# A change to a kernel

A Trainium2 kernel in Tile. Each change is traced through the code before it is run; then its result is given, and at the end why.

## The inputs

From the reference program:

~~~python
D_MODEL = 1024
BATCH = 1
SEQ = 512
DEPTH = 2
GRID_W = 64
CTX_LEN = 256
N_EVEN = (DEPTH + 1) // 2
N_ODD = DEPTH // 2
HEAD_DIM = 64
BLK = 128
A_HEADS = 4
A_DIM = 128
A_WIDTH = A_HEADS * A_DIM
A_CHUNK = 64
B_HEADS = 8
B_KV = 2
B_WIN = 128
C_HEADS = 8
C_KV = 2
D_HEADS = 8
NA_ROWS = 8
NA_COLS = 16
MIX_WIDTH = A_WIDTH + B_HEADS * HEAD_DIM
D_FF = 2816
ROPE_THETA = 10000.0
EPS = 1e-6
NEG = -1e30
EVEN_SPLITS = (A_WIDTH, A_WIDTH, A_WIDTH, A_WIDTH, 4 * A_HEADS, B_HEADS * HEAD_DIM, B_KV * HEAD_DIM, B_KV * HEAD_DIM)
ODD_SPLITS = (C_HEADS * HEAD_DIM, C_KV * HEAD_DIM, C_KV * HEAD_DIM, D_HEADS * HEAD_DIM, D_HEADS * HEAD_DIM, D_HEADS * HEAD_DIM)
EVEN_COLS = sum(EVEN_SPLITS)
ODD_COLS = sum(ODD_SPLITS)
kernel_name = 'hybrid_mlstm_swa_gqa_natten_prefix'
f32 = jnp.float32
_drawn_inputs = setup_inputs
def setup_inputs(seed: int = 0) -> dict:
    key = jax.random.key(seed)
    ks = jax.random.split(key, 24)
    nrm = lambda k, shape, s: jax.random.normal(k, shape, f32) * s
    D = D_MODEL
    gk = jax.random.split(ks[13], 4)
    mlstm_gate_b = jnp.concatenate([
        nrm(gk[0], (N_EVEN, A_HEADS), 0.1),
        3.0 + 3.0 * jax.random.uniform(gk[1], (N_EVEN, A_HEADS), f32),
        nrm(gk[2], (N_EVEN, A_HEADS), 0.1),
        3.0 + 3.0 * jax.random.uniform(gk[3], (N_EVEN, A_HEADS), f32)], axis=-1)
    return {
        'x': nrm(ks[0], (BATCH, SEQ, D), 1.0),
        'c': nrm(ks[1], (BATCH, D), 1.0),
        'ctx': nrm(ks[2], (BATCH, CTX_LEN, D), 1.0),
        'c_ctx': nrm(ks[3], (D,), 1.0),
        'ada_w': nrm(ks[4], (DEPTH, D, 6 * D), 0.3 * D ** -0.5),
        'ada_b': nrm(ks[5], (DEPTH, 6 * D), 0.02),
        'norm_g': 1.0 + nrm(ks[6], (DEPTH, 2, D), 0.02),
        'w_out': nrm(ks[7], (DEPTH, MIX_WIDTH, D), MIX_WIDTH ** -0.5),
        'ffn_up': nrm(ks[8], (DEPTH, D, 2 * D_FF), D ** -0.5),
        'ffn_conv_w': nrm(ks[9], (DEPTH, 3, 2 * D_FF), 3 ** -0.5),
        'ffn_conv_b': nrm(ks[10], (DEPTH, 2 * D_FF), 0.02),
        'ffn_down': nrm(ks[11], (DEPTH, D_FF, D), D_FF ** -0.5),
        'even_w_in': nrm(ks[12], (N_EVEN, D, EVEN_COLS), D ** -0.5),
        'mlstm_gate_b': mlstm_gate_b,
        'mlstm_head_g': 1.0 + nrm(ks[14], (N_EVEN, A_WIDTH), 0.02),
        'swa_qk_g': 1.0 + nrm(ks[15], (N_EVEN, 2, HEAD_DIM), 0.02),
        'swa_sink': nrm(ks[16], (N_EVEN, B_HEADS), 0.5),
        'odd_w_in': nrm(ks[17], (N_ODD, D, ODD_COLS), D ** -0.5),
        'gqa_qk_g': 1.0 + nrm(ks[18], (N_ODD, 2, HEAD_DIM), 0.02),
        'na_qk_g': 1.0 + nrm(ks[19], (N_ODD, 2, HEAD_DIM), 0.02),
        'na_rpb': nrm(ks[20], (N_ODD, D_HEADS, 2 * NA_ROWS - 1, 2 * NA_COLS - 1), 0.5),
    }
def setup_inputs(seed=0):
    import zlib
    import numpy as np
    out = dict(_drawn_inputs(seed))
    spreads = {}
    factors = {'norm_g': 8.0,
     'ffn_conv_b': 8.0,
     'mlstm_head_g': 8.0,
     'swa_qk_g': 8.0,
     'swa_sink': 8.0,
     'gqa_qk_g': 8.0,
     'na_qk_g': 8.0,
     'na_rpb': 8.0}
    for name, (base, spread) in spreads.items():
        noise = np.random.default_rng([zlib.crc32(name.encode()), seed]).standard_normal(out[name].shape)
        drawn = base * np.exp(spread * noise) if base else spread * noise
        out[name] = jnp.asarray(drawn.astype(out[name].dtype))
    for name, factor in factors.items():
        out[name] = (out[name] * factor).astype(out[name].dtype)
    return out
~~~

## The kernel

This version passes the check below. Parts that the changes do not touch are left out, as marked.

~~~python
from contextlib import ExitStack
import concourse.bass as bass
import concourse.tile as tile
from concourse import mybir
F32 = mybir.dt.float32
F32R = mybir.dt.float32r
I32 = mybir.dt.int32
AF = mybir.ActivationFunctionType
ALU = mybir.AluOpType
AX = mybir.AxisListType
PSUM = bass.MemoryType.PSUM
DRAM = bass.MemoryType.DRAM
P = 128
KT = 8
LAT = 512
CTX = 256
TOK = LAT + CTX
NLT = LAT // P
NTT = TOK // P
DFF_T = 22
NEG = -1e30
EPS = 1e-6
GROUPS = ((0, 8), (8, 15), (15, 22))
# ... lines 24 to 26 left out
BF = (2, 1, 1, 1, 3, 2)
PACE1, PACE, WP = 2.2, 2.5, 0.55
AHEAD = 2
PVUP = 300
MP = ((1, 2), (1, 3), (1, 4), (1, 5))
ORDER = mybir.DependencyInfo(mybir.DependencyClass.NoSync, mybir.DependencyReason.DATA)
AFTER = mybir.DependencyInfo(mybir.DependencyClass.Sync, mybir.DependencyReason.DATA)
class Net:
    def __init__(self, tc, ctx, d, out, dbg=None):
# ... lines 36 to 38 left out
        self.cst = en(tc.tile_pool(name="cst", bufs=1))
        self.res = en(tc.tile_pool(name="res", bufs=1))
        self.stg = en(tc.tile_pool(name="stg", bufs=1))
        self.dram = en(tc.tile_pool(name="dram", bufs=1, space=DRAM))
        self.ps = en(tc.tile_pool(name="ps", bufs=1, space=PSUM))
# ... lines 44 to 50 left out
    def n(self, s):
        self.uid += 1
        return f"{s}_{self.uid}"
    def pool(self, name, es, bufs=1, side=None):
        return es.enter_context(self.tc.tile_pool(name=name, bufs=bufs, reuse_waits="tile", side=side))
    def psum(self, tag, cols=512):
        bufs = {"s": 2, "t": 2, "mm": 1, "o": 1}[tag]
        return self.ps.tile([P, 1024 if tag == "s" else 512], F32, tag=tag, bufs=bufs, name=self.n(tag))
    def mmps(self):
        self.mmi += 1
        return self.psum(self.mmtags[self.mmi % len(self.mmtags)])
    def show(self, name, ap):
        if self.dbg and name in self.dbg:
            self.nc.sync.dma_start(self.dbg[name], ap)
    def load(self, name, shape, src):
        t = self.cst.tile(shape, F32, name=name)
        self.nc.sync.dma_start(t, src)
        return t
    def constants0(self):
        nc, d, cst = self.nc, self.d, self.cst
        self.cT = self.load("cT", [P, KT, 2], d["cT"])
        self.adab = self.load("adab", [P, 2, 48], d["adab"])
        self.normg = self.load("normg", [P, 4, KT], d["normg"])
        self.ident = cst.tile([P, P], F32, name="ident")
        nc.gpsimd.memset(self.ident, 1.0)
        nc.gpsimd.affine_select(self.ident, self.ident, pattern=[[1, P]], base=0, channel_multiplier=-1,
                                compare_op=ALU.is_equal, fill=0.0)
        self.pick = cst.tile([P, 2, 2], F32, name="pick")
        v = self.ident.rearrange("p (a q x) -> p a q x", a=2, q=2)[:, :, :, 0:2]
        nc.vector.tensor_tensor(self.pick, v[:, 0], v[:, 1], op=ALU.add)
        self.ones = cst.tile([P, 1], F32, name="ones")
        nc.gpsimd.memset(self.ones, 1.0)
        self.sc = cst.tile([P, KT, 32], F32, name="sc")
        nc.vector.memset(self.sc, 0.0)
        nc.scalar.activation(self.sc[:, :, 0:2], self.cT, AF.Silu)
        self.mod = [cst.tile([P, 48, 2], F32, name=f"mod{l}") for l in range(2)]
        self.avec = [[cst.tile([P, KT, 2], F32, name=f"avec{l}{i}") for i in range(2)] for l in range(2)]
    def constants(self):
        nc, d, load = self.nc, self.d, self.load
        self.headg = load("headg", [P, 4], d["headg"])
        self.gateb = load("gateb", [P, 16], d["gateb"].to_broadcast([P, 16]))
        self.sink = load("sink", [P, 8], d["sink"].to_broadcast([P, 8]))
        self.qkg = load("qkg", [P, 3, 2, 64], d["qkg"].to_broadcast([P, 384]).rearrange("p (a b c) -> p a b c", a=3, b=2))
        self.convw = load("convw", [P, 2, 3, 44], d["convw"])
        self.convb = load("convb", [P, 2, 44], d["convb"])
        self.cos = load("cos", [P, NLT, 64], d["cos"])
        self.sin = load("sin", [P, NLT, 64], d["sin"])
    def rsqrt(self, pool, ss, n, scale):
        nc = self.nc
        ms = pool.tile([P, n], F32, tag="rs_ms", bufs=2, name=self.n("ms"))
        y = pool.tile([P, n], F32, tag="rs_y", bufs=2, name=self.n("y"))
        t = pool.tile([P, n], F32, tag="rs_t", bufs=2, name=self.n("rt"))
        nc.vector.tensor_scalar(ms, ss, scale, EPS, op0=ALU.mult, op1=ALU.add)
        yi = y.bitcast(I32)
        nc.vector.tensor_scalar(yi, ms.bitcast(I32), 1, None, op0=ALU.logical_shift_right)
        nc.vector.tensor_scalar(yi, yi, -1.0, float(0x5F3759DF), op0=ALU.mult, op1=ALU.add)
        for _ in range(3):
            nc.vector.tensor_tensor(t, y, y, op=ALU.mult)
            nc.vector.scalar_tensor_tensor(t, t, -0.5, ms, op0=ALU.mult, op1=ALU.mult)
            nc.vector.scalar_tensor_tensor(y, t, 1.5, y, op0=ALU.add, op1=ALU.mult)
        return y
    def raw(self):
        return self.stg.tile([P, 1024], F32, tag="raw", bufs=WR, name=self.n("raw"))
    def wchunk(self, src, cols, keep=None):
        nc = self.nc
        raw = self.raw()
        new = keep or (lambda tag: self.stg.tile([P, 1024], F32R, tag=tag, bufs=WH, name=self.n(tag)))
        hi, lo = new("whi"), new("wlo")
        self.lead = nc.sync.dma_start(raw[:, :cols], src).ins.name
        nc.scalar.activation(hi[:, :cols], raw[:, :cols], AF.Copy)
        nc.gpsimd.tensor_tensor(lo[:, :cols], raw[:, :cols], hi[:, :cols], op=ALU.subtract)
        self.due = self.due + self.pace if self.work else 0.0
        while self.work and self.due >= 1.0:
            self.due -= 1.0
            self.step()
        return hi, lo
    def step(self):
        try:
            next(self.work[0])
        except StopIteration:
            self.work.pop(0)
    def flush(self):
        while self.work:
            self.step()
    def mm3(self, W, streams):
        nc = self.nc
        nk = len(W)
        for k, (wh, wl) in enumerate(W):
            for ps, hh, hl in streams:
                nc.tensor.matmul(ps, wh, hh(k), start=(k == 0), stop=False, skip_group_check=True)
            for ps, hh, hl in streams:
                nc.tensor.matmul(ps, wh, hl(k), start=False, stop=False, skip_group_check=True)
            for ps, hh, hl in streams:
                nc.tensor.matmul(ps, wl, hh(k), start=False, stop=(k == nk - 1), skip_group_check=True)
    def ada_round(self, l, r, pool, tag="o"):
        nc, d = self.nc, self.d
        acc = self.psum(tag)
        for k in range(KT):
            for h in range(2):
                raw = self.raw()
                dma = nc.sync.dma_start(raw, d["ada"][l, r, k, h])
                self.tc.add_manual_dep(dma.ins, self.lead, ORDER)
                for q in (2 * h, 2 * h + 1):
# ... lines 154 to 157 left out
        sb = pool.tile([P, 512], F32, tag="ada", bufs=1, name=self.n("adasb"))
        nc.vector.tensor_copy(sb, acc)
        tp = self.psum("t")
        for i in range(4):
            nc.tensor.transpose(tp[:, i * P:(i + 1) * P], sb[:, i * P:(i + 1) * P], self.ident)
        nc.vector.tensor_tensor(
            self.mod[l][:, r * 16:(r + 1) * 16, :].rearrange("p (q i) s -> p q i s", q=4),
            tp.rearrange("p (i q x) -> p q i x", q=4, x=32)[:, :, :, 0:2],
            self.adab[:, l, r * 16:(r + 1) * 16].rearrange("p (q i) -> p q i", q=4).unsqueeze(3).to_broadcast([P, 4, 4, 2]),
            op=ALU.add)
# ... lines 168 to 173 left out
    def ada_load(self, j, pool):
        raws = []
        for g in range(2):
            raw = pool.tile([P, 1024], F32, tag="raw0", bufs=RB0, name=self.n("raw")) if g else self.raw()
            self.nc.sync.dma_start(raw, self.d["ada0"][j, g].rearrange("p k c -> p (k c)"))
            raws.append(raw)
        return raws
    def ada_first(self, j, raws, pool):
        nc = self.nc
        acc = self.psum("t")
        for k in range(KT):
            for q in range(2):
                r = 64 * (k % 2) + 32 * q
                nc.tensor.matmul(acc[r:r + 32, :P], self.sc[:, k, :], raws[k // 4][:, (k % 4) * 256 + q * P:(k % 4) * 256 + q * P + P],
                                 start=(k < 2), stop=(k >= KT - 2), skip_group_check=True)
        sb = pool.tile([P, P], F32, tag="ada0", bufs=2, name=self.n("ada0"))
        nc.vector.tensor_copy(sb, acc[:, :P])
        tp = self.psum("t")
        nc.tensor.matmul(tp[:, 0:4], sb, self.pick.rearrange("p q s -> p (q s)"), start=True, stop=True)
        nc.vector.tensor_tensor(self.mod[0][:, 0:16, :].rearrange("p (a j) s -> p a j s", a=2)[:, :, j, :],
                                tp[:, 0:4].rearrange("p (q s) -> p q s", s=2),
                                self.adab[:, 0, 0:16].rearrange("p (a j) -> p a j", a=2)[:, :, j].unsqueeze(2).to_broadcast([P, 2, 2]),
                                op=ALU.add)
        nc.vector.tensor_scalar(self.avec[0][0][:, j, :], self.mod[0][:, 8 + j, :], 1.0, self.normg[:, 0, j:j + 1],
                                op0=ALU.add, op1=ALU.mult)
    def modcol(self, l, part, j, s):
        return self.mod[l][:, part * 8 + j, s:s + 1]
    def sq_acc(self, pool, acc, x, first, pool_add=False):
        nc = self.nc
        if first:
            nc.scalar.activation(acc, x, AF.Square)
        else:
            n = x.shape[-1]
            sq = pool.tile([P, 512], F32, tag="sq", bufs=self.nb[0], name=self.n("sq"))
            nc.scalar.activation(sq[:, :n], x, AF.Square)
            (nc.gpsimd if pool_add else nc.vector).tensor_tensor(acc, acc, sq[:, :n], op=ALU.add)
    def norm_stat(self, pool, *accs, tags=("t", "t")):
        nc = self.nc
        tp = self.psum(tags[0])
        at, nt = [], 0
        for acc, n in accs:
            at.append(nt)
            for t in range(n // P):
                nc.tensor.matmul(tp[:, nt:nt + 1], acc[:, t * P:(t + 1) * P], self.ones, start=True, stop=True)
                nt += 1
        y = self.rsqrt(pool, tp[:, :nt], nt, 1.0 / 1024)
        rbs = []
        for (acc, n), t0 in zip(accs, at):
            bp = self.psum(tags[1])
            for t in range(n // P):
                nc.tensor.matmul(bp[:, t * P:(t + 1) * P], y[:, t0 + t:t0 + t + 1].to_broadcast([P, P]), self.ident, start=True, stop=True)
            rb = pool.tile([P, 512], F32, tag="rb", bufs=2, name=self.n("rb"))
            nc.scalar.activation(rb[:, :n], bp[:, :n], AF.Copy)
            rbs.append(rb)
        return rbs
    def norm_tile(self, pool, l, i, j, X, rb, t0, n, s, hh, hl, o0):
        nc = self.nc
        tm = pool.tile([P, 512], F32, tag="ntmp", bufs=self.nb[1], name=self.n("ntmp"))
        a, b, c = tm[:, :n], X[:, j, t0:t0 + n], rb[:, :n]
        if (l, i, n) == (1, 0, LAT):
            a, b, c = a.rearrange("p (c r) -> p r c", r=8), b.rearrange("p (r c) -> p r c", r=8), c.rearrange("p (r c) -> p r c", r=8)
        nc.vector.scalar_tensor_tensor(a, b, self.avec[l][i][:, j, s:s + 1], c, op0=ALU.mult, op1=ALU.mult)
        sh = self.modcol(l, 3 * i, j, s)
        nc.scalar.activation(hh[:, j, o0:o0 + n], tm[:, :n], AF.Identity, bias=sh)
        nc.vector.scalar_tensor_tensor(hl[:, j, o0:o0 + n], tm[:, :n], sh, hh[:, j, o0:o0 + n], op0=ALU.add, op1=ALU.subtract)
    def norm_apply(self, pool, l, i, X, acc, t0, n, s, hh, hl, o0):
        rb, = self.norm_stat(pool, (acc, n))
        for j in range(KT):
            self.norm_tile(pool, l, i, j, X, rb, t0, n, s, hh, hl, o0)
    def htiles(self):
        r = self.res
        return (r.tile([P, KT, LAT], F32R, tag="hlh", name=self.n("hlh")), r.tile([P, KT, LAT], F32R, tag="hll", name=self.n("hll")),
                r.tile([P, KT, CTX], F32R, tag="hch", name=self.n("hch")), r.tile([P, KT, CTX], F32R, tag="hcl", name=self.n("hcl")))
    def chunks(self, blk, ncols, ksplit, keep=None):
        W = []
        for (k0, k1) in ksplit:
            hi, lo = self.wchunk(blk[:, k0:k1, :].rearrange("p k c -> p (k c)"), (k1 - k0) * ncols, keep)
            for k in range(k1 - k0):
                W.append((hi[:, k * ncols:(k + 1) * ncols], lo[:, k * ncols:(k + 1) * ncols]))
        return W
    def gemm_set(self, W, ncols, ts, H, evac):
        nc = self.nc
        for k in range(KT):
            for t, ps in ts:
                hh, hl, o = (H[0], H[1], t * P) if t < NLT else (H[2], H[3], (t - NLT) * P)
                a, b = hh[:, k, o:o + P], hl[:, k, o:o + P]
                nc.tensor.matmul(ps[:, :ncols], a, W[k][0], start=(k == 0), stop=False, skip_group_check=True)
                nc.tensor.matmul(ps[:, :ncols], a, W[k][1], start=False, stop=False, skip_group_check=True)
                nc.tensor.matmul(ps[:, :ncols], b, W[k][0], start=False, stop=(k == KT - 1), skip_group_check=True)
        for t, ps in ts:
            evac(t, ps[:, :ncols])
    def gemm_tok(self, blk, ncols, ksplit, tiles, H, evac):
        W = self.chunks(blk, ncols, ksplit)
        for t in tiles:
            self.gemm_set(W, ncols, [(t, self.mmps())], H, evac)
    def wide(self):
        s2 = [self.psum("s") for _ in range(2)]
        return [(t, s2[t // 2][:, t % 2 * 512:t % 2 * 512 + 512]) for t in range(NLT)]
    K2 = ((0, 4), (4, 8))
    def gate_rows(self, GI, GF, pool, cols):
        nc = self.nc
        NC = NTT
        def row(nm, zero=False):
            t = pool.tile([64, TOK], F32, name=self.n(nm))
            if zero:
                nc.gpsimd.memset(t, 0.0)
            return t
# ... lines 281 to 293 left out
        nc.vector.scalar_tensor_tensor(az, zs, -1.0, zs, op0=ALU.mult, op1=ALU.max)
        nc.scalar.activation(az, az, AF.Exp, scale=-1.0)
        nc.scalar.activation(az, az, AF.Ln, bias=1.0)
        nc.vector.scalar_tensor_tensor(zs, zs, 0.0, az, op0=ALU.min, op1=ALU.subtract)
        F, B = slice(0, 4), slice(32, 36)
# ... lines 299 to 304 left out
        def small(nm):
            t = pool.tile([64, NC], F32, name=self.n(nm))
            nc.vector.memset(t, 0.0)
            return t
# ... lines 309 to 325 left out
        M = cm
        dM = self.dram.tile([64, TOK], F32, name="dM")
        nc.sync.dma_start(dM, M)
        dD = self.dram.tile([1, 64 * NC], F32, name="dD")
        nc.sync.dma_start(dD.rearrange("o (p c) -> (o p) c", c=NC), dec)
        dbc = cols["pool"].tile([P, 64 * NC], F32, name="dbc")
# ... lines 332 to 334 left out
        nc.vector.tensor_tensor(az, b, M, op=ALU.add)
        nc.scalar.activation(az, az, AF.Exp, scale=-1.0)
        nc.vector.tensor_tensor(ch(kp), ch(a), bc(ml), op=ALU.subtract)
        nc.scalar.activation(kp, kp, AF.Exp)
        col = cols["pool"].tile([P, 4, NC, 2, 4], F32, name="gcols")
        for i, q in enumerate((a, zs, az, kp)):
            tp = self.psum("t")
            for c in range(NC):
                nc.tensor.transpose(tp[:, c * 64:(c + 1) * 64], q[:, c * P:(c + 1) * P], self.ident[:64, :64])
            nc.vector.tensor_copy(col[:, i], tp[:, :64 * NC].rearrange("p (c d x) -> p c d x", d=2, x=32)[:, :, :, 0:4])
        cols.update(col=col, dbc=dbc, dM=dM)
    def mlstm_head(self, h, qT, kT, V, hs, ss, pool, cols):
# ... lines 347 to 349 left out
        for d in range(2):
            r = 32 * d + h
            m = pool.tile([P, NTT, P], F32, tag="Mb", bufs=BF[0], name=self.n("Mb"))
# ... lines 353 to 357 left out
        kt = pool.tile([P, NTT, P], F32, tag="kt", bufs=BF[1], name=self.n("kt"))
        for g0, g1 in ((0, 4), (4, 6)):
            tp = self.psum("t")
            for c in range(g0, g1):
                nc.tensor.transpose(tp[:, (c - g0) * P:(c - g0 + 1) * P], kT[:, h, c * P:(c + 1) * P], self.ident)
            nc.scalar.activation(kt[:, g0:g1, :].rearrange("p c x -> p (c x)"), tp[:, :(g1 - g0) * P], AF.Copy)
        C = pool.tile([P, 2, NTT, 129], F32, tag="C", bufs=BF[2], name=self.n("C"))
        for d, order in ((0, (4, 5, 0, 1, 2, 3)), (1, (5, 4, 3, 2, 1, 0))):
            kw = pool.tile([P, NTT, P], F32, tag="kw", bufs=BF[3], name=self.n("kw"))
            nc.gpsimd.tensor_tensor(kw, kt, col[:, 3, :, d, h].unsqueeze(2).to_broadcast([P, NTT, P]), op=ALU.mult)
            for i, c in enumerate(order[:-1]):
                U = self.psum("t")
# ... lines 370 to 376 left out
        for c in (4, 5, 0, 1, 2, 3):
# ... lines 378 to 380 left out
            W = pool.tile([P, 2, P], F32, tag="W", bufs=BF[4], name=self.n("W"))
            for d in range(2):
                nc.scalar.activation(W[:, d], Mb[d][:, c], AF.Exp, scale=-1.0, bias=col[:, 0, c, d, h:h + 1])
            nc.vector.tensor_tensor(W, W, St[:, :P].unsqueeze(1).to_broadcast([P, 2, P]), op=ALU.mult)
            ps = self.psum("s").rearrange("p (d x) -> p d x", d=2)
            num = pool.tile([P, 2, 129], F32, tag="num", bufs=BF[5], name=self.n("num"))
            for d in range(2):
                inter = c != (4, 5)[d]
                nc.tensor.matmul(ps[:, d, 0:129], W[:, d], V[:, c, h, :], start=True, stop=True)
                if inter:
                    nc.tensor.matmul(ps[:, d, 129:258], qT[:, h, sl], C[:, d, c, :], start=True, stop=True)
                    nc.scalar.activation(num[:, d], ps[:, d, 129:258], AF.Identity, scale=col[:, 1, c, d, h:h + 1])
                    nc.vector.tensor_tensor(num[:, d], num[:, d], ps[:, d, 0:129], op=ALU.add)
                else:
                    nc.vector.tensor_copy(num[:, d], ps[:, d, 0:129])
            dn = pool.tile([P, 2], F32, tag="dn", bufs=2, name=self.n("dn"))
# ... lines 397 to 400 left out
            nc.vector.scalar_tensor_tensor(hs[:, c, h, :], num[:, 1, :P], dn[:, 1:2], num[:, 0, :P], op0=ALU.mult, op1=ALU.add)
            nc.scalar.activation(num[:, 0, :P], hs[:, c, h, :], AF.Square, accum_out=ss[:, c, h:h + 1])
    def rope_tables(self, pool, which, i, sq=0.125):
        nc = self.nc
# ... lines 405 to 417 left out
    def g_scaled(self, pool, which, i, sq=0.125):
        g = pool.tile([P, 64], F32, name=self.n("gq"))
        self.nc.vector.tensor_scalar(g, self.qkg[:, which, i, :], sq if i == 0 else 1.0, None, op0=ALU.mult)
        return g
    def qk_norm(self, pool, X, nt, nh, g, rope, tmp=None):
# ... lines 423 to 426 left out
        ss = pool.tile([P, nt * nh], F32, tag="qss", bufs=2, name=self.n("qss"))
        for t in range(nt):
            sq = tmp(pool)
            nc.scalar.activation(sq[:, :w], X[:, t, :], AF.Square)
            nc.vector.tensor_reduce(ss[:, t * nh:(t + 1) * nh], hv(sq[:, :w]), axis=AX.X, op=ALU.add)
        y = self.rsqrt(pool, ss, nt * nh, 1.0 / 64)
        for t in range(nt):
            x = hv(X[:, t, :])
            nc.vector.tensor_tensor(x, x, y[:, t * nh:(t + 1) * nh].unsqueeze(2).to_broadcast([P, nh, 64]), op=ALU.mult)
            if rope is None and g is None:
                continue
            if rope is None or t >= NLT:
                nc.gpsimd.tensor_tensor(x, x, g.unsqueeze(1).to_broadcast([P, nh, 64]), op=ALU.mult)
            else:
                gc, gs = rope
                rt = tmp(pool)
                rv = rt[:, :w].rearrange("p (h b f e) -> p h b f e", b=2, f=2, e=16)
                xv = X[:, t, :].rearrange("p (h b f e) -> p h b f e", b=2, f=2, e=16)
                gv = gs[:, t, :].rearrange("p (b f e) -> p b f e", b=2, f=2)
# ... lines 446 to 449 left out
                nc.vector.tensor_tensor(x, x, gc[:, t, :].unsqueeze(1).to_broadcast([P, nh, 64]), op=ALU.mult)
                nc.vector.tensor_tensor(X[:, t, :], X[:, t, :], rt[:, :w], op=ALU.add)
    def move(self, out, in_):
        self.moved = self.nc.sync.dma_start(out.bitcast(F32), in_.bitcast(F32)).ins.name
    def stacks(self, pool, X, c0, nt, tag, swapped, bufs=2, rev=False, g=None):
        nc = self.nc
        n = nt * P
        new = lambda: pool.tile([P, n], F32R, tag=tag, bufs=bufs, name=self.n(tag))
        T = [new(), new()]
        L = [new(), new()] if swapped else [pool.tile([P, TOK], F32R, tag="stL", bufs=1, name=self.n("stL"))[:, :n]] * 2
        for g0 in range(0, nt, 4):
            g1 = min(nt, g0 + 4)
            tp = self.psum("t")
            for t in range(g0, g1):
                nc.tensor.transpose(tp[:, (t - g0) * P:(t - g0 + 1) * P], X[:, t, c0:c0 + P], self.ident)
            src = tp[:, :(g1 - g0) * P]
            if rev:
                src = src[:, ::-1]
            c = lambda t: t[:, n - g1 * P:n - g0 * P] if rev else t[:, g0 * P:g1 * P]
            if g is not None:
                nc.scalar.activation(c(T[0]), src, AF.Copy, scale=g)
            else:
                nc.scalar.activation(c(T[0]), src, AF.Copy)
            if g is None:
                nc.vector.tensor_tensor(c(L[0]), src, c(T[0]), op=ALU.subtract)
            else:
                nc.vector.scalar_tensor_tensor(c(L[0]), src, g, c(T[0]), op0=ALU.mult, op1=ALU.subtract)
        A, B = slice(0, 64), slice(64, 128)
# ... lines 478 to 485 left out
    def probs(self, pool, Pt, src, mx, n, m=None, sign=1.0):
        nc = self.nc
        m = m or n
        sm = pool.tile([P, 1], F32, tag="sm", bufs=6, name=self.n("sm"))
        nc.scalar.activation(Pt[:, :m], src, AF.Exp, bias=mx, scale=sign, accum_out=sm)
        nc.vector.reciprocal(sm, sm)
        nc.gpsimd.tensor_scalar(Pt[:, :n], Pt[:, :n], sm, 0.0, op0=ALU.mult, op1=ALU.add)
    def ptile(self, pool):
        return pool.tile([P, self.maxn + self.padn], F32, tag="P", bufs=self.pbufs, name=self.n("P"))
    def turn(self, pool, Pts, nb):
# ... lines 496 to 498 left out
        for e in range(2):
            PT = pool.tile([P, self.maxn // P, P], F32, tag="PT", bufs=PTB, name=self.n("PT"))
            for g0 in range(0, nb, step):
                tp = self.psum("t")
                g1 = min(nb, g0 + step)
                for b in range(g0, g1):
                    nc.tensor.transpose(tp[:, (b - g0) * P:(b - g0 + 1) * P], Pts[e][:, b * P:(b + 1) * P], self.ident)
                dst = PT[:, g0:g1, :].rearrange("p b x -> p (b x)")
                if g0 == 0 and e < self.pve:
                    c = nc.vector.tensor_copy(dst, tp[:, :(g1 - g0) * P])
                else:
                    c = nc.scalar.activation(dst, tp[:, :(g1 - g0) * P], AF.Copy)
                copies.append(c.ins.name)
            PTs.append(PT)
        return PTs, copies
    def pvs(self, jobs):
        nc = self.nc
        first = True
        with self.tc.high_priority(offset=PVUP):
            for (PTs, _), keys, vcol, o in jobs:
                nb = len(keys)
                for b, kt in enumerate(keys):
                    for e in range(2):
                        m = nc.tensor.matmul(o[64 * e:64 * e + 64, :], vcol(kt, e), PTs[e][:, b, :],
                                             start=(b == 0), stop=(b == nb - 1), skip_group_check=True)
                        if first:
                            for (_, copies), *_ in jobs:
                                for c in copies:
                                    self.tc.add_manual_dep(m.ins, c, AFTER)
                            first = False
    def mix_out(self, ps, n, hi, lo):
        self.nc.scalar.activation(hi, ps[:, :n], AF.Copy)
        self.nc.vector.tensor_tensor(lo, ps[:, :n], hi, op=ALU.subtract)
    def start(self, X, H, pool, ev_gate, room):
        nc, d = self.nc, self.d
        self.constants0()
        raws, W = {}, []
        for k0 in range(0, KT, 2):
            nc.sync.dma_start(X[:, k0:k0 + 2, :LAT], d["xT"][:, k0:k0 + 2, :])
        raws[0] = self.ada_load(0, pool)
        for k0 in range(0, KT, 4):
            nc.sync.dma_start(X[:, k0:k0 + 4, LAT:], d["ctxT"][:, k0:k0 + 4, :])
        for (k0, k1) in ((0, 3), (3, 6), (6, 8)):
            hi, lo = self.wchunk(d["wg"][:, k0:k1, :].rearrange("p k c -> p (k c)"), (k1 - k0) * 272)
            W += [(hi[:, k * 272:(k + 1) * 272], lo[:, k * 272:(k + 1) * 272]) for k in range(k1 - k0)]
        def ada(j):
            if j < KT:
                self.ada_first(j, raws[j] if j in raws else self.ada_load(j, pool), pool)
        sums = [[room[:, 2 * i + h].rearrange("p a b -> p (a b)")[:, :n] for h in range(2)] for i, n in enumerate((LAT, CTX))]
        rbs = []
        for i, (a, b) in enumerate(((0, LAT), (LAT, TOK))):
            got = set()
            for j in range(KT):
                h = int(i == 0 and j in (1, 3))
                self.sq_acc(pool, sums[i][h], X[:, j, a:b], h not in got, h)
                got.add(h)
            if len(got) > 1:
                nc.vector.tensor_tensor(sums[i][0], sums[i][0], sums[i][1], op=ALU.add)
            rbs += self.norm_stat(pool, (sums[i][0], b - a), tags=(("t", "t"), ("mm", "o"))[i])
        for j in range(AHEAD):
            ada(j)
        s2 = [self.psum("s") for _ in range(2)]
        banks = [b[:, o:o + 272] for b in s2 for o in (0, 512)] + [self.psum("mm")[:, :272], self.psum("o")[:, :272]]
        for j in range(KT):
            ada(j + AHEAD)
            for (t0, n, s) in ((0, LAT, 0), (LAT, CTX, 1)):
                self.norm_tile(pool, 0, 0, j, X, rbs[s], t0, n, s, H[2 * s], H[2 * s + 1], 0)
            for t in range(NTT):
                hh, hl, o = (H[0], H[1], t * P) if t < NLT else (H[2], H[3], (t - NLT) * P)
                a, b = hh[:, j, o:o + P], hl[:, j, o:o + P]
                nc.tensor.matmul(banks[t], a, W[j][0], start=(j == 0), stop=False, skip_group_check=True)
                nc.tensor.matmul(banks[t], a, W[j][1], start=False, stop=False, skip_group_check=True)
                nc.tensor.matmul(banks[t], b, W[j][0], start=False, stop=(j == KT - 1), skip_group_check=True)
        self.constants()
        for t in range(NTT):
            ev_gate(t, banks[t])
    def even_mixer(self, es):
        nc, d = self.nc, self.d
        outer = self.pool("l0", es)
        kv = outer.tile([P, NTT, 256], F32, name="kv")
        bq = outer.tile([P, NTT, 512], F32, name="bq")
        hs = outer.tile([P, NTT, 4, P], F32, name="hs")
        ss = outer.tile([P, NTT, 4], F32, name="ss")
        ms = ExitStack()
        mp = self.pool("ml", ms)
        cols = {"pool": mp}
        rs = ExitStack()
        rp = self.pool("rows", rs)
        GI = rp.tile([P, NTT, 64], F32, name="GI")
        GF = rp.tile([P, NTT, 64], F32, name="GF")
        nc.gpsimd.memset(GI, 0.0)
        nc.gpsimd.memset(GF, 0.0)
        def ev_gate(t, ps):
            nc.scalar.activation(kv[:, t, :], ps[:, 16:272], AF.Copy)
            pv = ps[:, 0:16].rearrange("p (d g h) -> p d g h", d=2, g=2)
            gb = self.gateb.rearrange("p (d g h) -> p d g h", d=2, g=2)
            for g, G in enumerate((GI, GF)):
                nc.vector.tensor_tensor(G[:, t, :].rearrange("p (d x) -> p d x", d=2)[:, :, 0:4], pv[:, :, g, :], gb[:, :, g, :],
                                        op=ALU.add)
        X = self.res.tile([P, KT, TOK], F32, tag="xt", name="x0")
        H = self.htiles()
# ... lines 600 to 605 left out
        qk = self.res.tile([P, 2, 4, TOK], F32, tag="xt", name="qk")
        hp = self.pool("mlh", ms)
        V = hp.tile([P, NTT, 4, 129], F32, name="V")
        nc.gpsimd.memset(V[:, :, :, 128], 1.0)
# ... lines 610 to 612 left out
        def fm(i, h):
            hi, lo = self.wchunk(d["wqk"][4 * i + h].rearrange("p k c -> p (k c)"), 1024)
            W = [(hi[:, k * P:(k + 1) * P], lo[:, k * P:(k + 1) * P]) for k in range(KT)]
            sc = 1.0 if i == 0 else float(P) ** -0.5
            if h < 2:
                pl = self.psum("s")
                self.mm3(W, [(pl[:, :LAT], lambda k: H[0][:, k], lambda k: H[1][:, k]),
                             (pl[:, LAT:TOK], lambda k: H[2][:, k], lambda k: H[3][:, k])])
                nc.scalar.activation(qk[:, i, h, :], pl[:, :TOK], AF.Copy, scale=sc)
            else:
                for s, t0, n in ((0, 0, LAT), (1, LAT, CTX)):
                    pl = self.mmps()
                    self.mm3(W, [(pl[:, :n], lambda k: H[2 * s][:, k], lambda k: H[2 * s + 1][:, k])])
                    nc.scalar.activation(qk[:, i, h, t0:t0 + n], pl[:, :n], AF.Copy, scale=sc)
        def ev_v(b):
            return lambda t, ps: nc.vector.tensor_copy(V[:, t, 2 * b:2 * b + 2, 0:P], ps.rearrange("p (h e) -> p h e", h=2))
        def ev_bq(b):
            return lambda t, ps: nc.vector.tensor_copy(bq[:, t, b * 256:(b + 1) * 256], ps)
        tiles = range(NTT)
        for pr in range(2):
# ... lines 633 to 639 left out
            for h in (2 * pr, 2 * pr + 1):
                self.mlstm_head(h, qk[:, 0], qk[:, 1], V, hs, ss, hp, cols)
        self.mmtags = ["o"]
        self.work = [self.ada_round(0, 2, outer, "mm")]
# ... lines 644 to 649 left out
        self.qk_norm(hp, bq, NTT, 8, gq, self.rope_tables(hp, 0, 0, -0.125))
        ms.close()
        y = self.rsqrt(outer, ss.rearrange("p t h -> p (t h)"), NTT * 4, 1.0 / P)
        y2 = outer.tile([P, NTT * 4], F32, name="y2")
        nc.vector.tensor_scalar(y2, y, 0.5, None, op0=ALU.mult)
        def ev_ao(b):
            def f(t, ps):
                th = outer.tile([P, 256], F32, tag="th", bufs=2, name=self.n("th"))
                nc.scalar.activation(th, ps, AF.Tanh, scale=0.5)
                hv = hs[:, t, 2 * b:2 * b + 2, :].rearrange("p h e -> p (h e)")
                nc.vector.scalar_tensor_tensor(hv, th, 1.0, hv, op0=ALU.add, op1=ALU.mult)
                for h in (2 * b, 2 * b + 1):
                    nc.vector.tensor_scalar(hs[:, t, h, :], hs[:, t, h, :], y2[:, 4 * t + h:4 * t + h + 1], None, op0=ALU.mult)
            return f
        ap = self.pool("at0", es)
        self.pbufs = PB0
        mask = ap.tile([P, 7, P], F32, name="mask")
# ... lines 667 to 671 left out
        nsink = ap.tile([P, 8], F32, name="nsink")
# ... lines 673 to 675 left out
        def mixed(h):
            tp = self.psum("s")
            for t in range(NTT):
                nc.tensor.transpose(tp[:, t * P:(t + 1) * P], hs[:, t, h, :], self.ident)
            g = self.headg[:, h:h + 1]
            for i, (c0, c1) in enumerate(((0, LAT), (LAT, TOK))):
                nc.scalar.activation(M[2 * i][:, h, :], tp[:, c0:c1], AF.Identity, scale=g)
                nc.vector.scalar_tensor_tensor(M[2 * i + 1][:, h, :], tp[:, c0:c1], g, M[2 * i][:, h, :], op0=ALU.mult, op1=ALU.subtract)
        def pair(p, qs):
            kT, kS = ks[p // 2]
# ... lines 686 to 688 left out
            for i in range(NTT):
# ... lines 690 to 701 left out
                for e in range(2):
# ... lines 703 to 711 left out
                    mx = ap.tile([P, 1], F32, tag="mx", bufs=6, name=self.n("mx"))
                    Pt = self.ptile(ap)
                    nc.gpsimd.tensor_copy(Pt[:, n:n + 1], nsink[:, h:h + 1])
                    nc.vector.tensor_tensor_reduce(out=Pt[:, :n], in0=s[:, at:at + n],
                                                   in1=mask.rearrange("p b x -> p (b x)")[:, m0 * P:m0 * P + n],
                                                   scale=1.0, scalar=nsink[:, h:h + 1], op0=ALU.add, op1=ALU.min, accum_out=mx)
                    self.probs(ap, Pt, Pt[:, :n + 1], mx, n, n + 1, -1.0)
                    Pts.append(Pt)
# ... lines 720 to 732 left out
        Q, M = [prep(0)], []
        moved = self.moved
        first = pair(0, Q[0])
# ... lines 736 to 741 left out
        for _ in first:
# ... lines 743 to 746 left out
        X = self.res.tile([P, KT, TOK], F32, tag="xt", name="x1")
        for k0 in range(KT):
            for o, src in ((X[:, k0:k0 + 1, :LAT], d["xT"]), (X[:, k0:k0 + 1, LAT:], d["ctxT"])):
                dma = nc.sync.dma_start(o, src[:, k0:k0 + 1, :])
                self.tc.add_manual_dep(dma.ins, moved, ORDER)
# ... lines 752 to 755 left out
    def odd_mixer(self, H, xd, es):
        nc, d = self.nc, self.d
        outer = self.pool("l1", es, side="right")
        W = d["wodd"]
        cq = outer.tile([P, NLT, 512], F32, tag="cq", name="cq")
        oC = cq.rearrange("p t (a x) -> p a t x", x=P)
        big = self.res.tile([P, 6144], F32, tag="xt", name="l1xt")
# ... lines 763 to 765 left out
        def ev(dst, b, eng):
            def f(t, ps):
                o = dst[:, t, b * 256:(b + 1) * 256]
                if eng:
                    nc.vector.tensor_copy(o, ps)
                else:
                    nc.scalar.activation(o, ps, AF.Copy)
            return f
        def scores(q, ks, s):
            for j, (a, b) in enumerate(zip(q, ks)):
                nc.tensor.matmul(s[:, 0:512], a, b[:, 0:512], start=(j == 0), stop=(j == 1), skip_group_check=True)
                nc.tensor.matmul(s[:, 512:768], a, b[:, 512:768], start=(j == 0), stop=(j == 1), skip_group_check=True)
# ... lines 778 to 780 left out
        tmp = lambda pool: pool.tile([P, 256], F32, tag="nt", bufs=2, name=self.n("nt"))
        ckv = ap.tile([P, NTT, 256], F32, tag="ckv", name="ckv")
# ... lines 783 to 786 left out
        nag = ap.tile([P, 2], F32, name="nag")
# ... lines 788 to 791 left out
        wk = outer.tile([P, 2, 1024], F32R, tag="nq", name="wk")
# ... lines 793 to 800 left out
        nq = outer.tile([P, NLT, 512], F32, tag="nq", name="nq")
# ... lines 802 to 811 left out
        for p in range(4):
# ... lines 813 to 819 left out
            for i in range(NLT):
                Pts = []
                for e in range(2):
# ... lines 823 to 825 left out
                    mx = ap.tile([P, 1], F32, tag="mx", bufs=6, name=self.n("mx"))
# ... lines 827 to 841 left out
        def prepD(p):
# ... lines 843 to 845 left out
            E = (self.res.tile([P, 8, 256], F32, tag=("hch", "hcl")[p // 2], name=self.n("E")) if p % 2 else
                 ap.tile([P, 7, 256], F32, tag="E", bufs=1, name=self.n("E")))
            nc.gpsimd.memset(E[:, 3], 0.0)
            for e in range(2):
                h = 2 * p + e
                R = raw[:, e * 512:e * 512 + 265]
# ... lines 852 to 861 left out
        mid = ap.tile([P, 3, 512], F32, tag="ckv", name="mid")
        nc.sync.dma_start(mid[0:64], nv[64:128, 0:3, :])
        nc.sync.dma_start(mid[64:128], nv[0:64, 1:4, :])
        M = self.htiles()[:2]
# ... lines 866 to 870 left out
        for p in range(4):
            ks, qs, E = nxt
            def vcol(kt, e):
                c = slice(p * P + 64 * e, p * P + 64 * e + 64)
                return nv[:, kt, c] if kt < NTT else mid[:, kt - NTT, c]
# ... lines 876 to 879 left out
            for y in range(NLT):
# ... lines 881 to 884 left out
                for e in range(2):
                    s = self.psum("s")
                    K = ks[e][0]
# ... lines 888 to 890 left out
                    mx = ap.tile([P, 1], F32, tag="mx", bufs=6, name=self.n("mx"))
                    S = self.ptile(ap)
                    nc.vector.tensor_tensor_reduce(out=two(S), in0=two(s), in1=E[:, 4 + v:2:-1 - v, :] if e else E[:, v:4:3 - v, :],
                                                   scale=1.0, scalar=3.0e38, op0=ALU.add, op1=ALU.min, accum_out=mx)
                    self.probs(ap, S, S[:, 0:512], mx, 512, sign=-1.0)
                    Pts.append(S)
# ... lines 897 to 904 left out
        Xp = [outer.tile([P, 4, LAT], F32, tag=t, name="x" + t) for t in ("cq", "nq")]
# ... lines 906 to 910 left out
        X = self.res.tile([P, KT, TOK], F32, tag="xt", name="x2")
        return X, part, M
    def out_proj(self, l, ksel, xin, xout, streams, accs):
        nc, d = self.nc, self.d
        for jp in range(4):
            W = {0: [], 1: []}
# ... lines 917 to 923 left out
            for jj in range(2):
                j = 2 * jp + jj
                for i, (hh, hl, o0, n, t0, s) in enumerate(streams):
# ... lines 927 to 929 left out
                    nc.vector.scalar_tensor_tensor(xs, ps[:, :n], self.modcol(l, 2, j, s), xin(j)[:, t0:t0 + n], op0=ALU.mult, op1=ALU.add)
                    if accs is not None:
                        self.sq_acc(self.nrm, accs[i], xs, j == 0)
    def ffn(self, l, X, H, T, tail, es, fin=None, work=None):
# ... lines 934 to 937 left out
        def banks(j, half):
            if lat_only:
                u = self.psum("s" if j != 1 else ("mm", "o")[half])[:, :LAT]
                return [u[:, a:b] for a, b in segs] + [u]
            u = self.psum("s")
            return [u[:, a:b] for a, b in segs] + [u[:, :T]]
        def weights(j, half, spare=False):
            w = d["up"][l, j + half * DFF_T].rearrange("p k c -> p (k c)")
            n = 512 if spare else 1024
            W = []
            for c in range(0, 1024, n):
                keep = (lambda tag: gp.tile([P, T], F32R, tag=f"g{tag[1]}{6 + c // n}", bufs=1, name=self.n(tag))[:, :n]) if spare else None
                hi, lo = self.wchunk(w[:, c:c + n], n, keep)
                W += [(hi[:, k * P:(k + 1) * P], lo[:, k * P:(k + 1) * P]) for k in range(n // P)]
            return W
        def stream(us, i):
            a, b = segs[i]
            if lat_only and i == 0:
                return us[i], lambda k: H[2][:, k], lambda k: H[3][:, k]
            if lat_only or i == 0:
                return us[i], lambda k: H[0][:, k, a:b], lambda k: H[1][:, k, a:b]
            return us[i], lambda k: H[2][:, k], lambda k: H[3][:, k]
        def conv(j, half, us):
            f = j + half * DFF_T
            y = gp.tile([P, T], F32, tag=f"cv{half}", bufs=2, name=self.n("cv"))
            w = lambda i: self.convw[:, l, i, f:f + 1]
            if len(us) > 2:
                nc.scalar.activation(y, us[2], AF.Identity, scale=w(1), bias=self.convb[:, l, f:f + 1])
            else:
                for u, (a, b) in zip(us, segs):
                    nc.scalar.activation(y[:, a:b], u, AF.Identity, scale=w(1), bias=self.convb[:, l, f:f + 1])
            for u, (a, b) in [(us[2], (0, LAT))] if lat_only else zip(us, segs):
                n = b - a
# ... lines 971 to 975 left out
        for gi, (p0, p1) in enumerate(GROUPS):
            G = []
# ... lines 978 to 992 left out
            for j in range(p0, p1):
                cv = []
                for half in range(2):
                    u = ready.get((j, half))
                    if u is None:
                        W = weights(j, half)
# ... lines 999 to 1004 left out
                gh = gp.tile([P, T], F32R, tag=f"gh{j - p0}", bufs=1, name=self.n("gh"))
                gl = gp.tile([P, T], F32R, tag=f"gl{j - p0}", bufs=1, name=self.n("gl"))
# ... lines 1007 to 1015 left out
            for streams in passes:
                for j in range(KT):
                    nk = p1 - p0
                    hi, lo = self.wchunk(d["down"][l, j, :, p0:p1, :].rearrange("p k c -> p (k c)"), nk * P)
                    W = [(hi[:, k * P:(k + 1) * P], lo[:, k * P:(k + 1) * P]) for k in range(nk)]
# ... lines 1021 to 1023 left out
                    for o0, n, t0, s, acc in cut:
# ... lines 1025 to 1027 left out
                        nc.vector.scalar_tensor_tensor(xs, ps[:, :n], self.modcol(l, 5, j, s), xs, op0=ALU.mult, op1=ALU.add)
                        if acc is not None:
                            self.sq_acc(self.nrm, acc, xs, j == 0)
                        if fin and last:
                            fin(j, t0, n, xs)
                if last and streams[0][4] is not None:
                    yield streams[0]
    def acc(self, n):
        return self.nrm.tile([P, 512], F32, tag="acc", bufs=2, name=self.n("acc"))[:, :n]
    def run(self):
# ... lines 1038 to 1049 left out
        H = self.htiles()
# ... lines 1051 to 1055 left out
        with ExitStack() as es:
            al, ac = self.acc(LAT), self.acc(CTX)
            H2 = None
            for o0, n, t0, s, a in self.ffn(0, X, H, TOK, [(0, LAT, 0, 0, al), (LAT, CTX, LAT, 1, ac)], es, work=(later, WP)):
                if H2 is None:
                    H2 = self.htiles()
                self.norm_apply(self.nrm, 1, 0, X, a, t0, n, s, H2[2 * s], H2[2 * s + 1], 0)
        ns.close()
        xd = self.dram.tile([P, KT, LAT], F32, name="xd")
# ... lines 1065 to 1074 left out
        H = self.htiles()
# ... lines 1076 to 1080 left out
        def fin(j, t0, n, xs):
            nc.sync.dma_start(self.out[j * P:(j + 1) * P, t0:t0 + n], xs)
# ... lines 1083 to 1087 left out
_SHAPES = {
    "cT": (P, KT, 2), "adab": (P, 2, 48), "normg": (P, 4, KT), "headg": (P, 4), "gateb": (1, 16), "sink": (1, 8),
    "qkg": (1, 384), "convw": (P, 2, 3, 44), "convb": (P, 2, 44), "cos": (P, NLT, 64), "sin": (P, NLT, 64),
    "cos1": (P, NLT, 64), "sin1": (P, NLT, 64), "cmask": (P, 3, 32), "nag": (P, 2), "rpb": (8 * 465 + 128,), "xT": (P, KT, LAT), "ctxT": (P, KT, CTX),
    "ada": (2, 3, KT, 2, P, 1024), "ada0": (KT, 2, P, 4, 256), "wg": (P, KT, 272), "wqk": (8, P, KT, P), "wtok": (6, P, KT, 256),
    "wodd": (9, P, KT, 256), "wout": (2, 2, 4, P, 4, 256), "up": (2, 44, P, KT, P), "down": (2, 8, P, 22, P),
}
def layout(inputs):
    import numpy as np
    g = {k: np.asarray(v) for k, v in inputs.items()}
    C = np.ascontiguousarray
    D = 1024
# ... lines 1100 to 1103 left out
    a["adab"] = C(g["ada_b"].reshape(2, 48, P).transpose(2, 0, 1))
    a["ada"] = C(g["ada_w"].reshape(2, KT, P, 3, 2, 1024).transpose(0, 3, 1, 4, 2, 5))
    a["ada0"] = C(g["ada_w"][0][:, 0:2048].reshape(2, 4, P, 2, KT, P).transpose(4, 0, 2, 1, 3, 5)).reshape(KT, 2, P, 4, 256)
    a["normg"] = C(g["norm_g"].reshape(4, KT, P).transpose(2, 0, 1))
# ... lines 1108 to 1130 left out
    sgn = np.tile(np.concatenate([-np.ones(16), np.ones(16)]), 2).astype(f)
# ... lines 1132 to 1145 left out
def build(nc, dbg_shapes=None):
    d = {k: nc.dram_tensor(k, s, F32, kind="ExternalInput").ap() for k, s in _SHAPES.items()}
    out = nc.dram_tensor("out", (1024, LAT), F32, kind="ExternalOutput").ap()
    dbg = {k: nc.dram_tensor("dbg_" + k, s, dt, kind="ExternalOutput").ap() for k, (s, dt) in (dbg_shapes or {}).items()}
    with tile.TileContext(nc, schedule_with_timeline_sim=True) as tc:
        with ExitStack() as ctx:
            Net(tc, ctx, d, out, dbg).run()
def kernel(**inputs):
    import numpy as np
    import concourse.bacc as bacc
    from concourse.bass_utils import run_bass_kernel_spmd
    nc = bacc.Bacc("TRN2", target_bir_lowering=False, num_devices=1)
    build(nc)
    r = run_bass_kernel_spmd(nc, [layout(inputs)], core_ids=[0])
    return np.ascontiguousarray(np.asarray(r.results[0]["out"]).T)[None]
~~~

## The check

Each version is built for the chip and then run in the instruction-level simulator with its race detector on. The run must end, and the outputs must be finite and agree with the reference within bounds. A version can fail by a data race, a semaphore race, a deadlock, NaN or inf, wrong values, a read of memory that it has not written, or a refusal by the build. The simulator fills memory that was never written with NaN and refuses most reads of bytes that still belong to an earlier tile. Tile gives a tile its slot at its first write; tiles of one tag take their slots in the order in which the code first writes them, while other ready work may be reordered; a deadlock over slots is found when the kernel is built. The race detector takes semaphore waits and drains, with what follows from them, as order. Queue order serves between TensorE's matmuls and transposes, except in the row-tile case below; on another engine it does not order a compute instruction's write after an earlier compute instruction's read, whatever the distance. It also counts as data races, when nothing orders them, two engines on one PSUM bank and 32-partition quadrant, reads included; two matmuls from different row tiles of one tiling mode into one bank and quadrant; and two Pool instructions in which different Q7 cores both read or both write the same 16 partitions, the cores being counted from each operand's start partition. A wait on an engine's compute instruction covers its earlier compute instructions. Most reads of SBUF or PSUM bytes last written under another tensor's name are refused, padding included.

## Change 1, to the kernel above

~~~diff
--- before.py
+++ after.py
@@ -109,6 +109,19 @@
             nc.vector.scalar_tensor_tensor(t, t, -0.5, ms, op0=ALU.mult, op1=ALU.mult)
             nc.vector.scalar_tensor_tensor(y, t, 1.5, y, op0=ALU.add, op1=ALU.mult)
         return y
+    def rsqrt_ps(self, pool, ss, n, scale, room):
+        nc = self.nc
+        y = pool.tile([P, n], F32, tag="rs_y", bufs=2, name=self.n("y"))
+        ms, m2, t = (room[:, i * n:(i + 1) * n] for i in range(3))
+        nc.vector.tensor_scalar(ms, ss, scale, EPS, op0=ALU.mult, op1=ALU.add)
+        nc.vector.tensor_scalar(t.bitcast(I32), ms.bitcast(I32), 1, None, op0=ALU.logical_shift_right)
+        nc.vector.tensor_scalar(y.bitcast(I32), t.bitcast(I32), -1.0, float(0x5F3759DF), op0=ALU.mult, op1=ALU.add)
+        nc.vector.tensor_scalar(m2, ms, -0.5, None, op0=ALU.mult)
+        for _ in range(3):
+            nc.vector.tensor_tensor(t, m2, y, op=ALU.mult)
+            nc.vector.tensor_tensor(t, t, y, op=ALU.mult)
+            nc.vector.scalar_tensor_tensor(y, t, 1.5, y, op0=ALU.add, op1=ALU.mult)
+        return y
     def raw(self):
         return self.stg.tile([P, 1024], F32, tag="raw", bufs=WR, name=self.n("raw"))
     def wchunk(self, src, cols, keep=None):
@@ -216,7 +229,7 @@
             for t in range(n // P):
                 nc.tensor.matmul(tp[:, nt:nt + 1], acc[:, t * P:(t + 1) * P], self.ones, start=True, stop=True)
                 nt += 1
-        y = self.rsqrt(pool, tp[:, :nt], nt, 1.0 / 1024)
+        y = self.rsqrt_ps(pool, tp[:, :nt], nt, 1.0 / 1024, tp[:, 64:])
         rbs = []
         for (acc, n), t0 in zip(accs, at):
             bp = self.psum(tags[1])
@@ -544,6 +557,8 @@
         def ada(j):
             if j < KT:
                 self.ada_first(j, raws[j] if j in raws else self.ada_load(j, pool), pool)
+        for j in range(AHEAD):
+            ada(j)
         sums = [[room[:, 2 * i + h].rearrange("p a b -> p (a b)")[:, :n] for h in range(2)] for i, n in enumerate((LAT, CTX))]
         rbs = []
         for i, (a, b) in enumerate(((0, LAT), (LAT, TOK))):
@@ -555,8 +570,6 @@
             if len(got) > 1:
                 nc.vector.tensor_tensor(sums[i][0], sums[i][0], sums[i][1], op=ALU.add)
             rbs += self.norm_stat(pool, (sums[i][0], b - a), tags=(("t", "t"), ("mm", "o"))[i])
-        for j in range(AHEAD):
-            ada(j)
         s2 = [self.psum("s") for _ in range(2)]
         banks = [b[:, o:o + 272] for b in s2 for o in (0, 512)] + [self.psum("mm")[:, :272], self.psum("o")[:, :272]]
         for j in range(KT):
~~~

### Trace

1. The hunks in order.
 - Hunk 1 adds `rsqrt_ps`. It takes one SBUF tile from tag `rs_y` and three views `ms, m2, t` of `room`, each n columns wide, with int32 bitcasts of three operands.
 - Hunk 2 makes `norm_stat` call it with `tp[:, :nt]` and `tp[:, 64:]`, where `tp` is a one-bank PSUM tile of tag `tags[0]` ("t" or "mm"). Tags `rs_ms` and `rs_t` drop out of `norm_stat`'s use.
 - Hunks 3 and 4 move `for j in range(AHEAD): ada(j)` from after the two norm statistics to before `sums`. This touches PSUM tag "t", tags `raw`, `raw0`, `ada0`, and `mod[0]`, `avec[0][0]`.

2. Column ranges of hunk 2. `psum` gives `[P, 512]` F32 for "t" and "mm", so `tp[:, 64:]` is 448 columns of the same 2 KiB bank. In `start`, the first call has n = 512, so nt = 4: `ms` is columns 64-67, `m2` 68-71, `t` 72-75. The second call has n = 256, nt = 2: 64-65, 66-67, 68-69. A call with both accumulators would have nt = 6 and end at column 81. The statistics lie in columns 0 to nt-1. The ranges are disjoint and in bounds.

3. Operand legality on VectorE. The Trainium skill's PSUM page says that a VectorE instruction may take at most one tensor from PSUM, a second being read as zeros. Is there an instruction with two?
 - `tensor_scalar(ms, ss, ...)`: one input, PSUM.
 - `t.bitcast(I32)` from `ms.bitcast(I32)`: one input, PSUM.
 - `y.bitcast(I32)` from `t.bitcast(I32)`: one, PSUM.
 - `tensor_scalar(m2, ms, -0.5, ...)`: one, PSUM.
 - `tensor_tensor(t, m2, y)`: `m2` PSUM, `y` SBUF.
 - `tensor_tensor(t, t, y)`: `t` PSUM, `y` SBUF.
 - `scalar_tensor_tensor(y, t, 1.5, y)`: `t` PSUM, `y` SBUF.
 Keeping the old body would have put `t` and `ms` together in one instruction; the new order of products avoids that. All PSUM writes are 4-byte (F32 or I32) at 4-byte starts, so the narrow-write hazard is absent. No instruction has two SBUF tensors, so the quadrant condition cannot arise either.

4. Arithmetic, with ms = 1. The shift of 0x3F800000 gives 0x1FC00000 in `t`. Times -1 plus 0x5F3759DF gives about 0x3F7759DF, so y is near 0.966; the fp32 rounding of the large integers is the one the earlier body had, since the same two operations run on the same values. Then `m2` = -0.5. First trip: t = -0.483, then t = -0.4667, then y = (1.5 - 0.4667) * 0.966 = 0.998. The second gives about 0.99999, and the third closes on 1. This is y(1.5 - 0.5 ms y²); scaling by -0.5 is exact, so only the order of roundings differs. `t` is overwritten as a float only after the integer in it has been consumed by the write of `y`. The values hold.

5. First writes. Columns 0 to nt-1 of `tp` are written by matmuls with `start=True, stop=True`. `ms` is written before the shift and before `m2`; `t` before `y`; `y` before the loop. `ms`, `m2` and `t` are under `tp`'s own name, so none of their bytes comes from an earlier tile. The matmul into column `nt` clears only bits of the bank, not the data of earlier columns, and all these matmuls precede the Vector writes, because `ss` spans every column.

6. Bank conflicts and ordering. Could another engine be on `tp`'s bank while VectorE works in it for fourteen instructions? `tp` is written by TensorE only in the loop before. The next TensorE work is `bp`, a separate tile, so another bank, and its stationary operand `y[:, t0 + t:t0 + t + 1]` needs the final write of `y`. ScalarE reads `bp`, not `tp`. Same-engine read after write and write after read between the Vector instructions are tracked accesses of one tile, so the framework emits waits. The VectorE page warns that the DRAIN is no fence; the tracked waits, not queue order, supply the order here. A bank's next tile waits for the release of `tp`, which depends on all accessors including the last `scalar_tensor_tensor`.

7. Do Vector writes leave `has_written` state that spoils later accumulation? The PSUM page states that VectorE neither sets nor clears the bits. The next users begin with `start`: `bp` per column block, `ada_first` with `start=(k < 2)` (k = 0 opens quadrants 0 and 1, k = 1 opens 2 and 3), `banks[t]` with `start=(j == 0)`. Stale columns 64-81 are overwritten or unread.

8. Slots of tag "t" after the move, with 2 buffers. Order of first writes: acc0, tp0 (ada 0), acc1, tp1 (ada 1), then the norm `tp` and `bp` for the latents. acc1 takes acc0's slot after `tensor_copy(sb, acc[:, :P])`; tp1 takes tp0's after the add into `mod`. Norm `tp` takes acc1's; `bp` takes tp1's. Each release rests on earlier work only. With two accumulators, a second `bp` takes `tp`'s slot, and `y` is already finished by the first `bp`. The context call uses "mm" and "o", one buffer each, freed before `banks` requests them.

9. Could the moved ada(1) wait on something now behind it? `ada_load(1, pool)` takes `raw` and `raw0`. The order on tag `raw` is raws[0] half 0, three wg chunks, ada 1 half 0, as before the change, since nothing in the statistics takes `raw`. WR, WH and RB0 are on left-out lines. For any WR, a reuse waits for `ada_first(0)` or for a chunk's `hi` and `lo`, neither of which needs the statistics. `raw0` half 1 waits at most for `ada_first(0)`. Moving `ada(0)` earlier in the code only brings that release forward. No cycle forms.

10. Inputs of the moved block: `self.sc`, `self.pick`, `self.adab`, `self.normg` all come from `constants0`, called first. `ada` is defined just above the moved loop; it captures `raws`, with raws[0] filled. `rbs` and `sums` are not used by it. It writes `mod[0]` columns j and 8 + j and `avec[0][0][:, j]`, read only in `norm_tile` for that j. The later loop calls `ada(j + AHEAD)` for j = 0..7, giving 2 to 7 and then nothing, so each column is still produced once, before its use.

11. Space. `norm_stat`'s pool loses two small tags and gains none; PSUM tiles are unchanged in size and count. `rs_y` keeps its two buffers: `y` of the latent call is read by the `bp` matmuls before a third allocation could reuse it, under the release wait.

12. Weighing. No printed line gives a fault. The riskiest access is the Newton loop with scratch in PSUM, closed by `nc.vector.tensor_tensor(t, m2, y, op=ALU.mult)` and its neighbours each carrying only one PSUM tensor. Remaining doubt lies in left-out callers of `norm_stat` and the unprinted buffer counts. The forecast is that the version passes.

Verdict before the run: it passes the check (chance of passing: 89 in 100).

### Result

The version passed the check.

## Why change 1 passed

A near version was refused by the build:

~~~text
AssertionError: tensor_tensor: in0 and in1 cannot both be in PSUM; an instruction reads at most one non-scalar input from PSUM (copy one to SBUF first)
  line 607, in even_mixer: self.start(X, H, self.nrm, ev_gate, hs)
  line 563, in start: rbs += self.norm_stat(pool, (sums[i][0], b - a), tags=(("t", "t"), ("mm", "o"))[i])
  line 223, in norm_stat: y = self.rsqrt(pool, tp[:, :nt], nt, 1.0 / 1024, tp[:, 64:])
  line 112, in rsqrt: nc.vector.tensor_tensor(t, y, y, op=ALU.mult)
~~~

From that version to this one:

~~~diff
--- before.py
+++ after.py
@@ -96,22 +96,31 @@
         self.cos = load("cos", [P, NLT, 64], d["cos"])
         self.sin = load("sin", [P, NLT, 64], d["sin"])
-    def rsqrt(self, pool, ss, n, scale, room=None):
-        nc = self.nc
-        out = pool.tile([P, n], F32, tag="rs_y", bufs=2, name=self.n("y"))
-        if room is None:
-            ms = pool.tile([P, n], F32, tag="rs_ms", bufs=2, name=self.n("ms"))
-            t = pool.tile([P, n], F32, tag="rs_t", bufs=2, name=self.n("rt"))
-            y = out
-        else:
-            ms, t, y = (room[:, i * n:(i + 1) * n] for i in range(3))
+    def rsqrt(self, pool, ss, n, scale):
+        nc = self.nc
+        ms = pool.tile([P, n], F32, tag="rs_ms", bufs=2, name=self.n("ms"))
+        y = pool.tile([P, n], F32, tag="rs_y", bufs=2, name=self.n("y"))
+        t = pool.tile([P, n], F32, tag="rs_t", bufs=2, name=self.n("rt"))
         nc.vector.tensor_scalar(ms, ss, scale, EPS, op0=ALU.mult, op1=ALU.add)
         yi = y.bitcast(I32)
         nc.vector.tensor_scalar(yi, ms.bitcast(I32), 1, None, op0=ALU.logical_shift_right)
         nc.vector.tensor_scalar(yi, yi, -1.0, float(0x5F3759DF), op0=ALU.mult, op1=ALU.add)
-        for i in range(3):
+        for _ in range(3):
             nc.vector.tensor_tensor(t, y, y, op=ALU.mult)
             nc.vector.scalar_tensor_tensor(t, t, -0.5, ms, op0=ALU.mult, op1=ALU.mult)
-            nc.vector.scalar_tensor_tensor(out if i == 2 else y, t, 1.5, y, op0=ALU.add, op1=ALU.mult)
-        return out
+            nc.vector.scalar_tensor_tensor(y, t, 1.5, y, op0=ALU.add, op1=ALU.mult)
+        return y
+    def rsqrt_ps(self, pool, ss, n, scale, room):
+        nc = self.nc
+        y = pool.tile([P, n], F32, tag="rs_y", bufs=2, name=self.n("y"))
+        ms, m2, t = (room[:, i * n:(i + 1) * n] for i in range(3))
+        nc.vector.tensor_scalar(ms, ss, scale, EPS, op0=ALU.mult, op1=ALU.add)
+        nc.vector.tensor_scalar(t.bitcast(I32), ms.bitcast(I32), 1, None, op0=ALU.logical_shift_right)
+        nc.vector.tensor_scalar(y.bitcast(I32), t.bitcast(I32), -1.0, float(0x5F3759DF), op0=ALU.mult, op1=ALU.add)
+        nc.vector.tensor_scalar(m2, ms, -0.5, None, op0=ALU.mult)
+        for _ in range(3):
+            nc.vector.tensor_tensor(t, m2, y, op=ALU.mult)
+            nc.vector.tensor_tensor(t, t, y, op=ALU.mult)
+            nc.vector.scalar_tensor_tensor(y, t, 1.5, y, op0=ALU.add, op1=ALU.mult)
+        return y
     def raw(self):
         return self.stg.tile([P, 1024], F32, tag="raw", bufs=WR, name=self.n("raw"))
@@ -221,5 +230,5 @@
                 nc.tensor.matmul(tp[:, nt:nt + 1], acc[:, t * P:(t + 1) * P], self.ones, start=True, stop=True)
                 nt += 1
-        y = self.rsqrt(pool, tp[:, :nt], nt, 1.0 / 1024, tp[:, 64:])
+        y = self.rsqrt_ps(pool, tp[:, :nt], nt, 1.0 / 1024, tp[:, 64:])
         rbs = []
         for (acc, n), t0 in zip(accs, at):
~~~

The change was most likely to break on the scratch for the Newton loop, which now lies in PSUM as `tp[:, 64:]`. The PSUM page of the Trainium skill states the rule: a VectorE instruction may take at most one tensor input from PSUM, and a second is read as zeros with no error. The builder enforces that rule.

In the near version `ms`, `t` and `y` were all views of `room`, so `tensor_tensor(t, y, y, op=ALU.mult)` read PSUM through both inputs. The message names that line: "in0 and in1 cannot both be in PSUM". One tensor given twice counts twice. Behind it, `scalar_tensor_tensor(t, t, -0.5, ms, ...)` would have broken the same rule; that line was not reached.

`rsqrt_ps` allocates `y` from `pool`, so it is in SBUF, and folds -0.5 into `m2` with a one-input instruction. The square is never formed: `tensor_tensor(t, m2, y)` and `tensor_tensor(t, t, y)` each pair one PSUM view with `y`, and the update of `y` reads `t` and `y`. In the kernel before the change `ms`, `y` and `t` were pool tiles in SBUF, with only `ss` in PSUM.

For four statistics the scratch covers columns 64 to 75, clear of columns 0 to 3, all inside one bank.

On a chip. No chip run of this version is shown, and a pass in the simulator leaves that open.

The trace in hindsight. The forecast was right. Step 3 decided it: it listed the PSUM inputs of every new instruction and found at most one in each. Its remark that the old body would put `t` and `ms` together is true; the near version stopped one line earlier, at `y` with `y`.

Step 6 is false in "for fourteen instructions": four instructions precede the loop and three trips of three follow, which makes 13. The conclusion does not depend on the count.

Step 10 is false in saying that everything it lists is read only in `norm_tile`: column 8 + j of `mod[0]` is read in `ada_first` itself, by the `tensor_scalar` that writes `avec[0][0][:, j, :]`, while `norm_tile` reads column j and `avec`. The producer still comes before each reader, so its conclusion stands.

Step 9 argued for any `WR`, and step 12 left the unprinted callers of `norm_stat` and the unprinted buffer counts in doubt; the pass settles both for this build and check.

To carry over. When a VectorE routine's scratch moves from SBUF to PSUM, count the PSUM tensor inputs of every instruction in it, counting one tensor used for both inputs as two.
